# A change to a kernel

A Trainium2 kernel in Tile for eight cores. Each change is traced through the code before it is run; then its result is given, and at the end why.

## The inputs

From the reference program:

~~~python
D_MODEL = 1024
BATCH = 1
SEQ = 256
DEPTH = 1
MEM_LEN = 256
D_RNN = D_MODEL
LRU_HEADS = 16
LRU_HEAD_DIM = D_RNN // LRU_HEADS
LRU_CONV = 4
LRU_C = 8.0
D_CONV = D_MODEL
CONF_KERNEL = 31
N_BRANCH = 2
D_IN = 2 * D_RNN + 2 * D_CONV + N_BRANCH * D_MODEL
XA_HEADS = 4
XA_HEAD_DIM = D_MODEL // XA_HEADS
N_EXPERTS = 32
TOP_K = 4
D_EXPERT = D_MODEL
SWIGLU_ALPHA = 1.702
SWIGLU_LIMIT = 7.0
MOE_BLOCK = 256
NORM_EPS = 1e-5
kernel_name = "hybrid_rglru_conformer_xattn_moe_encoder"
~~~

The reference program's inputs, by name, type and shape, before any split over the cores:

~~~text
x: bfloat16 [1, 256, 1024]
mem: bfloat16 [1, 256, 1024]
norm_mix_g: bfloat16 [1, 1024]
w_in: bfloat16 [1, 1024, 6144]
b_branch_gate: bfloat16 [1, 2, 1024]
lru_conv_w: bfloat16 [1, 4, 1024]
lru_conv_b: bfloat16 [1, 1024]
lru_w_a: bfloat16 [1, 2, 16, 64, 64]
lru_b_a: bfloat16 [1, 2, 1024]
lru_w_i: bfloat16 [1, 2, 16, 64, 64]
lru_b_i: bfloat16 [1, 2, 1024]
lru_lambda: bfloat16 [1, 2, 1024]
w_rnn_out: bfloat16 [1, 1024, 1024]
conf_dw_w: bfloat16 [1, 31, 1024]
conf_dw_b: bfloat16 [1, 1024]
conf_ln_g: bfloat16 [1, 1024]
conf_ln_b: bfloat16 [1, 1024]
w_conf_out: bfloat16 [1, 1024, 1024]
w_out: bfloat16 [1, 1024, 1024]
norm_xa_g: bfloat16 [1, 1024]
norm_mem_g: bfloat16 [1, 1024]
xa_w_q: bfloat16 [1, 1024, 1024]
xa_w_kv: bfloat16 [1, 1024, 2048]
xa_w_o: bfloat16 [1, 1024, 1024]
norm_ffn_g: bfloat16 [1, 1024]
router_w: bfloat16 [1, 1024, 32]
router_b: bfloat16 [1, 32]
exp_w_up: bfloat16 [1, 32, 1024, 2048]
exp_b_up: bfloat16 [1, 32, 2048]
exp_w_down: bfloat16 [1, 32, 1024, 1024]
exp_b_down: bfloat16 [1, 32, 1024]
final_norm_g: bfloat16 [1024]
~~~

## The kernel

This version passes the check below.

~~~python
import concourse.bass as bass
from concourse import mybir
BF = mybir.dt.bfloat16
F32 = mybir.dt.float32
I32 = mybir.dt.int32
AF = mybir.ActivationFunctionType
ALU = mybir.AluOpType
AX = mybir.AxisListType
ALL = ("core_a", "core_b", "hbm")
RG = [list(range(8))]
EPS = 1e-5
DEBUG = ""
NRING = 6
SLOT = 4096
NTMP = 10
CAP = 64
def input_shard_spec():
    col = (None, None, ALL)
    return {
        "b_branch_gate": col,
        "lru_conv_w": col,
        "lru_conv_b": (None, ALL),
        "lru_w_a": (None, None, ALL, None, None),
        "lru_b_a": col,
        "lru_w_i": (None, None, ALL, None, None),
        "lru_b_i": col,
        "lru_lambda": col,
        "w_rnn_out": col,
        "conf_dw_w": col,
        "conf_dw_b": (None, ALL),
        "conf_ln_g": (None, ALL),
        "conf_ln_b": (None, ALL),
        "w_conf_out": col,
        "w_out": col,
        "norm_xa_g": (None, ALL),
        "xa_w_q": (None, None, ("core_a", "core_b")),
        "xa_w_o": col,
        "norm_ffn_g": (None, ALL),
        "router_w": (None, ALL, None),
        "exp_w_up": (None, ALL, None, None),
        "exp_b_up": (None, ALL, None),
        "exp_w_down": (None, ALL, None, None),
        "exp_b_down": (None, ALL, None),
        "final_norm_g": (ALL,),
    }
def kernel(tc, ins, outs):
    nc = tc.nc
    V, S, G, T = nc.vector, nc.scalar, nc.gpsimd, nc.tensor
    out = outs[0]
    def dep(a, b):
        tc.add_manual_dep(
            a.ins, b.ins.name,
            mybir.DependencyInfo(mybir.DependencyClass.Sync, mybir.DependencyReason.DATA),
            reason="bounded load queue")
    with tc.sbuf_pool(name="cst", bufs=1) as cp, tc.sbuf_pool(name="tmp", bufs=NTMP) as tp, tc.sbuf_pool(name="big", bufs=1) as bp:
        names = [0]
        def sb(shape, dt=F32, pool=cp):
            names[0] += 1
            return pool.tile(shape, dt, name=f"t{names[0]}")
        def tmp(shape, dt=F32):
            return tp.tile(shape, dt, name="tmp")
        def at(off, shape, dt=BF):
            names[0] += 1
            return bp.tile(shape, dt, name=f"b{names[0]}", offset=int(off))
        BX = 0
        M1 = [24832 + i * SLOT for i in range(9)]
        M2 = [24832 + (9 + i) * SLOT for i in range(7)]
        M3 = [24832 + (16 + i) * SLOT for i in range(4)]
        RS = [24832 + (20 + i) * SLOT for i in range(NRING)]
        M4 = [24832 + (20 + NRING + i) * SLOT for i in range(3)]
        st_sb, stg = sb([128, 4]), sb([128, 8, 4])
        yr, yrg = sb([128, 512], BF), at(M3[0], [128, 8, 512])
        sl, slg = [sb([128, 256], BF) for _ in range(2)], [at(M3[2 + a], [128, 8, 256]) for a in range(2)]
        x2p, x2g = [sb([128, 97]) for _ in range(2)], [sb([128, 8, 97]) for _ in range(2)]
        rec = [sb([128, 8, 128], BF) for _ in range(2)]
        x3p, x3g = [sb([128, 65]) for _ in range(2)], [sb([128, 8, 65]) for _ in range(2)]
        mgo, oo = ([sb([128, 256], BF) for _ in range(2)] for _ in range(2))
        x1p = at(BX + 20512, [128, 4, 2, 129], F32)
        ident = sb([128, 128], BF)
        G.memset(ident[:], 0.0)
        G.affine_select(out=ident[:], in_=ident[:], compare_op=ALU.not_equal, fill=1.0, base=0,
                        pattern=[[-1, 128]], channel_multiplier=1)
        mhalf = sb([128, 4])
        V.memset(mhalf[:], -0.5)
        pid = nc.sync.partition_id()
        xt = at(M1[3], [128, 2, 1024])
        nc.sync.dma_start(out=xt[:], in_=ins["x"][0].rearrange("(a p) f -> p a f", p=128))
        R0, R1, R2 = sb([8, 128], BF), sb([50, 128], BF), sb([7, 128], BF)
        row = {}
        n = 0
        for nm, ap, cnt, eng in (
            ("gmix", ins["norm_mix_g"][0].rearrange("(k p) -> k p", p=128), 8, R0),
            ("dw", ins["conf_dw_w"][0], 31, R1),
            ("cw", ins["lru_conv_w"][0], 4, R1), ("cb", ins["lru_conv_b"][:, :], 1, R1),
            ("lam", ins["lru_lambda"][0], 2, R1), ("ba", ins["lru_b_a"][0], 2, R1), ("bi", ins["lru_b_i"][0], 2, R1),
            ("gmem", ins["norm_mem_g"][0].rearrange("(k p) -> k p", p=128), 8, R1),
            ("db", ins["conf_dw_b"][:, :], 1, 0), ("lg", ins["conf_ln_g"][:, :], 1, 0),
            ("lb", ins["conf_ln_b"][:, :], 1, 0), ("bg", ins["b_branch_gate"][0], 2, 0),
            ("gxa", ins["norm_xa_g"][:, :], 1, 0), ("gff", ins["norm_ffn_g"][:, :], 1, 0),
        ):
            n = {"dw": 8, "db": 60}.get(nm, n)
            row[nm] = (n, cnt, ap)
            if eng:
                n0 = n - (0 if eng is R0 else 8)
                (G if nm in ("lam", "ba", "bi", "gmem") else S).dma_start(out=eng[n0:n0 + cnt, :], in_=ap)
            if nm == "cb":
                S.activation(sb([128, 1])[:], mhalf[:, 0:1], AF.Tanh)
            n += cnt
        def small(*nms):
            for nm in nms:
                n, c, ap = row[nm]
                nc.sync.dma_start(out=R2[n - 60:n - 60 + c, :], in_=ap)
        wbd = at(M1[6] + 8960, [128, 4, 128])
        G.memset(wbd[:], 0.0)
        def gatew(gi, nm):
            for h in range(2):
                nc.sync.dma_start(
                    out=wbd[h * 64:(h + 1) * 64, gi:gi + 2, h * 64:(h + 1) * 64],
                    in_=ins[nm][0, :, h].rearrange("z i j -> i z j"))
        wi = at(M1[0], [128, 6, 8, 128])
        wv_in = ins["w_in"][0].rearrange("(k p) (s f) -> p s k f", p=128, s=6)
        def load_wi(s):
            nc.sync.dma_start(out=wi[:, s], in_=wv_in[:, s, :, bass.ds(pid * 128, 128)])
        load_wi(3)
        load_wi(2)
        gatew(0, "lru_w_a")
        load_wi(0)
        gatew(2, "lru_w_i")
        memt = at(M2[0], [128, 2, 1024])
        nc.sync.dma_start(out=memt[:], in_=ins["mem"][0].rearrange("(a p) f -> p a f", p=128))
        load_wi(1)
        small("db", "lg")
        load_wi(4)
        small("lb", "bg")
        load_wi(5)
        small("gxa", "gff")
        def colw(nm, off, rows="(p k) f -> p k f"):
            t = at(off, [128, 8, 128])
            nc.sync.dma_start(out=t[:], in_=ins[nm][0].rearrange(rows, p=128))
            return t
        rw, rbr, fgr, bup, bdn = sb([128, 32], BF), sb([1, 32], BF), sb([1, 128], BF), sb([64, 128], BF), sb([4, 1024], BF)
        wrnn = colw("w_rnn_out", M2[3])
        nc.sync.dma_start(out=rw[:], in_=ins["router_w"][0])
        kvv = ins["xa_w_kv"][0].rearrange("(k p) f -> p k f", p=128)
        wk, wv, wq = at(M2[5], [128, 8, 256]), at(M4[0], [128, 8, 256]), at(M2[6], [128, 8, 256])
        nc.sync.dma_start(out=wk[:], in_=kvv[:, :, bass.ds((pid // 2) * 256, 256)])
        nc.sync.dma_start(out=rbr[:], in_=ins["router_b"][:, :])
        nc.sync.dma_start(out=wv[:], in_=kvv[:, :, bass.ds((pid // 2) * 256 + 1024, 256)])
        nc.sync.dma_start(out=fgr[:], in_=ins["final_norm_g"][:].rearrange("(o f) -> o f", o=1))
        wcf = colw("w_conf_out", M2[3] + 2048)
        nc.sync.dma_start(out=bup[:], in_=ins["exp_b_up"][0].rearrange("e (f p) -> (e f) p", p=128))
        wout = colw("w_out", M2[4])
        nc.sync.dma_start(out=bdn[:], in_=ins["exp_b_down"][0])
        nc.sync.dma_start(out=wq[:], in_=ins["xa_w_q"][0].rearrange("(k p) f -> p k f", p=128))
        wo = colw("xa_w_o", M2[4] + 2048, "(k p) f -> p k f")
        order = RS + [M1[6], M1[7], M1[8]] + M1[0:6] + [M2[0]] + M3 + [M2[3], M2[5], M2[6], M2[1], M2[2]] + M4 + [M2[4]]
        sched = [("u", 0), ("u", 1), ("d", 0), ("u", 2), ("d", 1), ("u", 3), ("d", 2), ("d", 3)]
        bank = {"u": [[] for _ in range(4)], "d": [[] for _ in range(4)]}
        srcs = []
        for kind, e in sched:
            for k in range(8 if kind == "u" else 4):
                if kind == "u":
                    src = ins["exp_w_up"][0, e, k * 128:(k + 1) * 128, :]
                    srcs.append((kind, e, [src[:, 0:1024], src[:, 1024:2048]]))
                else:
                    src = ins["exp_w_down"][0, e, k * 256:(k + 1) * 256, :]
                    srcs.append((kind, e, [src[0:128, :], src[128:256, :]]))
        done, freed = [0], [0]
        def halves_to(n_, ins_=None):
            while done[0] < min(n_, 2 * len(srcs)):
                i, h = divmod(done[0], 2)
                kind, e, src = srcs[i]
                if h == 0:
                    bank[kind][e].append(at(order[i % len(order)], [128, 2, 1024]))
                d = nc.sync.dma_start(out=bank[kind][e][-1][:, h], in_=src[h])
                if ins_ is not None:
                    dep(d, ins_)
                done[0] += 1
        def burst(n_, ins_=None):
            halves_to(min(done[0] + n_, 2 * len(order)), ins_)
        def used():
            freed[0] += 1
            halves_to(2 * (freed[0] + len(order)))
        burst(11)
        identf = sb([128, 128])
        V.tensor_copy(identf[:], ident[:])
        tri = sb([128, 128], BF)
        G.memset(tri[:], 1.0)
        G.affine_select(out=tri[:], in_=tri[:], compare_op=ALU.is_ge, fill=0.0, base=0,
                        pattern=[[1, 128]], channel_multiplier=-1)
        io_i = sb([128, CAP], I32)
        G.iota(io_i[:], pattern=[[1, CAP]], base=1, channel_multiplier=0)
        onesb = sb([128, 128], BF)
        V.memset(onesb[:], 1.0)
        onesf = sb([128, 128])
        V.memset(onesf[:], 1.0)
        iot = sb([128, CAP], BF)
        V.tensor_copy(iot[:], io_i[:])
        vpad = sb([128, 2, 286], BF)
        V.memset(vpad[:], 0.0)
        xpad = sb([128, 2, 259], BF)
        V.memset(xpad[:], 0.0)
        mg, og = ([at(M + a * SLOT, [128, 8, 256]) for a in range(2)] for M in (BX, BX + 8192))
        x1g = at(BX + 16384, [128, 8, 129], F32)
        cc_cm = tc.collective(replica_groups=RG, sems=15,
                              shared_outs=[t[:] for t in (stg, yrg, *slg, *mg, x1g, *og, *x2g, *rec, *x3g)])
        cc = cc_cm.__enter__()
        sem = list(cc.sems)
        H = [slice(a * 128, (a + 1) * 128) for a in range(2)]
        def split(dst, src):
            S.copy(dst[:, 0], src)
            return V.tensor_tensor(dst[:, 1], src, dst[:, 0], op=ALU.subtract)
        DEAL = "R (j k) f -> S (R j) k f"
        def gather(dst, src, pattern="R p f -> S p R f"):
            s = sem.pop()
            dst = dst[:]
            inc = cc.remote_dma_broadcast_einops(dst, src[:], remote_sem=s, repeat=pattern, sizes={"k": 8} if pattern is DEAL else None)
            cc.wait_inc(s, inc, acquire=[dst])
        def pow_m05(dst, src, n_):
            G.tensor_tensor(dst, src, mhalf[:, 0:n_], op=ALU.pow)
        def rstd_of(ss, n_=2):
            t = sb([128, n_])
            r = sb([128, n_])
            V.tensor_scalar(t[:], ss, 1.0 / 1024, EPS, op0=ALU.mult, op1=ALU.add)
            pow_m05(r[:], t[:], n_)
            return r
        fin_dbg = []
        psU_cm = tc.psum_pool(name="psU", bufs=1)
        pu2 = psU_cm.__enter__()
        psA_cm = tc.psum_pool(name="psA", bufs=6)
        pp = psA_cm.__enter__()
        def ps(shape, dt=F32):
            return pp.tile(shape, dt, name="ps")
        def mm(o, l, r, i, n_):
            T.matmul(o, l, r, start=(i == 0), stop=(i == n_ - 1))
        wrm = sb([128, 512], BF)
        V.memset(wrm[:], 0.0)
        pw = ps([128, 512])
        vec = sb([128, 96])
        def rows(R, n, lo):
            p = ps([128, n], BF)
            T.transpose(p[:], R[:], ident[0:n, 0:n])
            V.tensor_copy(vec[:, lo:lo + n], p[:])
        def vc(nm, i=0, w=1):
            return vec[:, row[nm][0] + i:row[nm][0] + i + w]
        hvec = sb([128, 96])
        def hv(nm, i=0, w=1):
            return hvec[:, row[nm][0] + i:row[nm][0] + i + w]
        vecb, hident, dg = sb([128, 64], BF), sb([128, 128], BF), at(M1[6], [128, 35, 128])
        sp, ch, nch = sb([128, 2]), sb([128, 2]), sb([128, 2])
        bro, rwf = sb([128, 160]), sb([128, 32])
        rb, fg = bro[:, 0:32], bro[:, 32:160]
        def prep_vectors():
            V.tensor_scalar(hident[:], ident[:], 0.5, None, op0=ALU.mult)
            V.tensor_copy(vecb[:, 0:58], vec[:, 0:58])
            V.tensor_scalar(hvec[:, 0:58], vec[:, 0:58], 0.5, None, op0=ALU.mult)
            d0 = row["dw"][0] + 16
            G.tensor_tensor(dg[:, 16:31], hident[:].unsqueeze(1).to_broadcast([128, 15, 128]),
                            vecb[:, d0:d0 + 15].unsqueeze(2).to_broadcast([128, 15, 128]), op=ALU.mult)
        def taps(js):
            for j in js:
                V.tensor_scalar(dg[:, j], hident[:], vc("dw", j), None, op0=ALU.mult)
        def taps4():
            V.tensor_tensor(dg[:, 31:35], identf[:].unsqueeze(1).to_broadcast([128, 4, 128]),
                            vc("cw", 0, 4).unsqueeze(2).to_broadcast([128, 4, 128]), op=ALU.mult)
        def prep_lambda():
            u0, u1, u2, u3 = sb([128, 2]), sb([128, 2]), sb([128, 2]), sb([128, 2])
            V.tensor_scalar(u0[:], vc("lam", 0, 2), -1.0, None, op0=ALU.mult)
            V.tensor_tensor(u0[:], u0[:], vc("lam", 0, 2), op=ALU.max)
            S.activation(u1[:], u0[:], AF.Exp, scale=-1.0)
            yield
            V.tensor_scalar(u2[:], u1[:], 1.0, None, op0=ALU.add)
            S.activation(u3[:], u2[:], AF.Ln)
            yield
            V.tensor_scalar(u0[:], u2[:], -1.0, None, op0=ALU.add)
            V.tensor_tensor(u0[:], u1[:], u0[:], op=ALU.subtract)
            V.reciprocal(u2[:], u2[:])
            V.tensor_tensor(u0[:], u0[:], u2[:], op=ALU.mult)
            V.tensor_tensor(u3[:], u3[:], u0[:], op=ALU.add)
            V.tensor_scalar(u0[:], vc("lam", 0, 2), -1.0, 0.0, op0=ALU.mult, op1=ALU.max)
            V.tensor_tensor(sp[:], u0[:], u3[:], op=ALU.add)
            V.tensor_scalar(ch[:], sp[:], -4.0, None, op0=ALU.mult)
            V.tensor_scalar(nch[:], sp[:], 4.0, None, op0=ALU.mult)
            yield
        def prep_rows():
            pb = ps([128, 160])
            T.matmul(pb[:, 0:32], onesb[0:1, :], rbr[:], start=True, stop=True)
            T.matmul(pb[:, 32:160], onesb[0:1, :], fgr[:], start=True, stop=True)
            V.tensor_copy(bro[:], pb[:])
            V.tensor_copy(rwf[:], rw[:])
        def norm_stats(src):
            ss = sb([128, 2])
            junk, jv = tmp([128, 1024], BF), tmp([128, 1024], BF)
            V.tensor_tensor_reduce(out=jv[:], in0=src[:, 1], in1=src[:, 1], scale=1.0, scalar=0.0, op0=ALU.mult, op1=ALU.add, accum_out=ss[:, 1:2])
            S.activation(junk[:], src[:, 0], AF.Square, accum_out=ss[:, 0:1])
            return ss
        def norm_T(src, bs):
            pq = {b: ps([128, 2, 256], BF) for b in bs}
            for b in bs:
                for i in range(2):
                    for a in range(2):
                        k = 2 * b + i
                        T.transpose(pq[b][:, i, a * 128:(a + 1) * 128], src[:, a, k * 128:(k + 1) * 128], ident[:])
            return pq
        def norm_split(pq, gname, o):
            for b in pq:
                for i in range(2):
                    S.activation(o[:, 2 * b + i, 0], pq[b][:, i], AF.Copy, scale=vc(gname, 2 * b + i))
                for i in range(2):
                    kk = 2 * b + i
                    V.scalar_tensor_tensor(o[:, kk, 1], pq[b][:, i], vc(gname, kk), o[:, kk, 0], op0=ALU.mult, op1=ALU.subtract)
        def bcast_rows(cols):
            w = cols.shape[1]
            p = ps([128, w * 128])
            for j in range(w):
                T.matmul(p[:, j * 128:(j + 1) * 128], cols[:, j:j + 1].to_broadcast([128, 128]), identf[:], start=True, stop=True)
            return p
        ET = mybir.EngineType
        order_cm = tc.manual_schedule(engines={ET.PE, ET.DVE, ET.Activation, ET.Pool})
        order_cm.__enter__()
        pidv = nc.vector.partition_id()
        ssx = norm_stats(xt)
        hT = at(M1[4], [128, 8, 2, 256])
        def warm(n):
            p = pu2.tile([128, 512], F32, name="pu")
            for _ in range(n):
                T.matmul(p[:], wrm[:, 0:128], wrm[:], start=True, stop=True)
        warm(4)
        ph = norm_T(xt, range(4))
        rows(R0, 8, 0)
        warm(4)
        xo = sb([128, 2, 128], BF)
        V.tensor_copy(xo[:], xt[:, :, bass.ds(pidv * 128, 128)])
        pxo = ps([128, 256], BF)
        for a in range(2):
            T.transpose(pxo[:, H[a]], xo[:, a], ident[:])
        xT = sb([128, 256])
        S.copy(xT[:], pxo[:])
        rows(R1, 50, 8)
        rx = rstd_of(ssx[:])
        prep_vectors()
        norm_split(ph, "gmix", hT)
        lam_steps = prep_lambda()
        next(lam_steps)
        rbc = sb([128, 256])
        def zacc(p, s, lo=0, hi=16):
            for i in range(lo, hi):
                mm(p[:], wi[:, s, i // 2], hT[:, i // 2, i % 2], i, 16)
        def zout(p):
            o = tmp([128, 256])
            V.tensor_tensor(o[:], p[:], rbc[:], op=ALU.mult)
            return o
        pzg = ps([128, 256])
        zacc(pzg, 3)
        prb = bcast_rows(rx)
        next(lam_steps)
        S.copy(rbc[:], prb[:])
        taps(range(0, 6))
        zg = zout(pzg)
        pzv = ps([128, 256])
        zacc(pzv, 2)
        thg = tmp([128, 256])
        S.activation(thg[:], zg[:], AF.Tanh, scale=0.5)
        taps(range(6, 14))
        zv = zout(pzv)
        vf = tmp([128, 256])
        V.scalar_tensor_tensor(vf[:], thg[:], 1.0, zv[:], op0=ALU.add, op1=ALU.mult)
        pzr = ps([128, 256])
        zacc(pzr, 0)
        split(vpad[:, :, 15:271], vf[:])
        taps(range(14, 16))
        taps4()
        next(lam_steps)
        zr = zout(pzr)
        split(xpad[:, :, 2:258], zr[:])
        pc, pxc = ps([128, 256]), ps([128, 256])
        xc, xcs = sb([128, 256]), sb([128, 2, 256], BF)
        def conv(lo, hi):
            for j in range(lo, hi):
                mm(pc[:], dg[:, j // 2], vpad[:, j % 2, j // 2:j // 2 + 256], j, 62)
        mT = at(M2[1], [128, 8, 2, 256])
        norm_split(norm_T(memt, (0, 1)), "gmem", mT)
        conv(0, 16)
        for i in range(8):
            mm(pxc[:], dg[:, 31 + i // 2], xpad[:, i % 2, i // 2:i // 2 + 256], i, 8)
        V.tensor_scalar(xc[:], pxc[:], vc("cb"), None, op0=ALU.add)
        split(xcs, xc[:])
        conv(16, 26)
        pr, pi = ps([128, 2, 256]), ps([128, 2, 256])
        for pz, w0 in ((pr, 0), (pi, 2)):
            for z in range(2):
                for q in range(2):
                    mm(pz[:, z], wbd[:, w0 + z], xcs[:, q], q, 2)
        rows(R2, 7, 60)
        V.tensor_scalar(hvec[:, 60:67], vec[:, 60:67], 0.5, None, op0=ALU.mult)
        conv(26, 62)
        ssm = sb([128, 2])
        mjunk = tmp([128, 1024], BF)
        V.tensor_tensor_reduce(out=mjunk[:], in0=memt[:, 0], in1=memt[:, 0], scale=1.0, scalar=0.0, op0=ALU.mult, op1=ALU.add, accum_out=ssm[:, 0:1])
        thr, thi = tmp([128, 2, 256]), tmp([128, 2, 256])
        av, qv = tmp([128, 2, 256]), tmp([128, 2, 256])
        for z in range(2):
            S.activation(thr[:, z], pr[:, z], AF.Tanh, scale=0.5, bias=hv("ba", z))
        for z in range(2):
            S.activation(av[:, z], thr[:, z], AF.Exp, scale=ch[:, z:z + 1], bias=ch[:, z:z + 1])
        for z in range(2):
            S.activation(qv[:, z], thr[:, z], AF.Tanh, scale=nch[:, z:z + 1], bias=nch[:, z:z + 1])
        for z in range(2):
            S.activation(thi[:, z], pi[:, z], AF.Tanh, scale=0.5, bias=hv("bi", z))
        a2, uu = tmp([128, 2, 256]), tmp([128, 2, 256])
        V.tensor_tensor(a2[:], av[:], av[:], op=ALU.mult)
        V.scalar_tensor_tensor(a2[:], a2[:], 1.0, qv[:], op0=ALU.add, op1=ALU.mult)
        S.activation(a2[:], a2[:], AF.Sqrt)
        for z in range(2):
            V.scalar_tensor_tensor(uu[:, z], thi[:, z], 1.0, xc[:], op0=ALU.add, op1=ALU.mult)
        V.scalar_tensor_tensor(uu[:], uu[:], 0.5, a2[:], op0=ALU.mult, op1=ALU.mult)
        hf, hb = tmp([128, 256]), tmp([128, 258])
        c2 = at(M4[1] + 2048, [128, 2, 256], F32)
        V.tensor_scalar(c2[:, 0], pc[:], vc("db"), None, op0=ALU.add)
        S.activation(c2[:, 1], c2[:, 0], AF.Square)
        S.activation(sb([128, 1])[:], mhalf[:, 0:1], AF.Tanh)
        V.tensor_tensor_scan(hf[:], av[:, 0], uu[:, 0], 0.0, op0=ALU.mult, op1=ALU.add)
        pmem = norm_T(memt, (2, 3))
        pst = ps([128, 4])
        for a in range(2):
            for q in range(2):
                T.matmul(pst[:, 2 * q + a:2 * q + a + 1], c2[:, q, a * 128:(a + 1) * 128], onesf[:, 0:1], start=True, stop=True)
        sent = V.tensor_copy(st_sb[:], pst[:])
        gather(stg, st_sb)
        burst(8, sent)
        pzgr = ps([128, 256])
        zacc(pzgr, 1)
        V.tensor_tensor_scan(hb[:, 256:0:-1], av[:, 1, ::-1], uu[:, 1, ::-1], 0.0, op0=ALU.mult, op1=ALU.add)
        G.tensor_tensor(hf[:], hf[:], hb[:, 1:257], op=ALU.add)
        norm_split(pmem, "gmem", mT)
        S.activation(mjunk[:], memt[:, 1], AF.Square, accum_out=ssm[:, 1:2])
        zgr = zout(pzgr)
        mr = rstd_of(ssm[:])
        tg0, tg1 = (at(M4[2] + 2048 + i * 1024, [128, 256], F32) for i in range(2))
        pz0, pz1 = ps([128, 256]), ps([128, 256])
        zacc(pz0, 4)
        tot = sb([128, 4])
        mv, ab, mq = sb([128, 4]), sb([128, 4]), sb([128, 2])
        sg, tg, ge = tmp([128, 256]), tmp([128, 256]), tmp([128, 256])
        S.activation(sg[:], zgr[:], AF.Square)
        V.tensor_reduce(tot[:], stg[:].rearrange("p r s -> p s r"), axis=AX.X, op=ALU.add)
        V.tensor_scalar(mv[:], tot[:], 1.0 / 1024, None, op0=ALU.mult)
        V.tensor_scalar(sg[:], sg[:], 0.044715, 1.0, op0=ALU.mult, op1=ALU.add)
        V.tensor_tensor(mq[:], mv[:, 0:2], mv[:, 0:2], op=ALU.mult)
        V.tensor_tensor(sg[:], sg[:], zgr[:], op=ALU.mult)
        V.tensor_tensor(mq[:], mv[:, 2:4], mq[:], op=ALU.subtract)
        V.tensor_scalar(mq[:], mq[:], 0.0, EPS, op0=ALU.max, op1=ALU.add)
        pow_m05(ab[:, 0:2], mq[:], 2)
        S.activation(tg[:], sg[:], AF.Tanh, scale=0.7978845608028654)
        V.scalar_tensor_tensor(ge[:], tg[:], 1.0, zgr[:], op0=ALU.add, op1=ALU.mult)
        V.scalar_tensor_tensor(ab[:, 2:4], mv[:, 0:2], -1.0, ab[:, 0:2], op0=ALU.mult, op1=ALU.mult)
        V.scalar_tensor_tensor(hf[:], ge[:], 0.5, hf[:], op0=ALU.mult, op1=ALU.mult)
        sent = split(yr[:].rearrange("p (h t) -> p h t", h=2), hf[:])
        gather(yrg, yr, DEAL)
        KT, Vm, mbs = at(M4[1], [128, 2, 256], F32), at(M4[2], [128, 2, 256], F32), sb([128, 256])
        def keys(p, dt, lo, hi):
            for k in range(lo, hi):
                mm(p[:], wk[:, k // 2, dt * 128:(dt + 1) * 128], mT[:, k // 2, k % 2], k, 16)
        def values(mt):
            p = ps([128, 256])
            for k in range(16):
                mm(p[:], mT[:, k // 2, k % 2, mt * 128:(mt + 1) * 128], wv[:, k // 2], k, 16)
            return p
        def vout(mt, p):
            S.mul(Vm[:, mt], p[:], mr[:, mt:mt + 1])
        mbc = bcast_rows(mr)
        S.copy(mbs[:], mbc[:])
        pk = [ps([128, 256])]
        keys(pk[0], 0, 0, 8)
        pab = bcast_rows(ab)
        keys(pk[0], 0, 8, 16)
        zacc(pz1, 5)
        cn, thn = tmp([128, 256]), tmp([128, 256])
        V.tensor_tensor(cn[:], c2[:, 0], pab[:, 0:256], op=ALU.mult)
        V.tensor_tensor(cn[:], cn[:], pab[:, 256:512], op=ALU.add)
        S.activation(thn[:], cn[:], AF.Tanh, scale=hv("lg"), bias=hv("lb"))
        V.tensor_scalar(cn[:], cn[:], hv("lg"), hv("lb"), op0=ALU.mult, op1=ALU.add)
        for a in range(2):
            V.scalar_tensor_tensor(cn[:, H[a]], thn[:, H[a]], 1.0, cn[:, H[a]], op0=ALU.add, op1=ALU.mult)
            sent = split(sl[a][:].rearrange("p (h t) -> p h t", h=2), cn[:, H[a]])
            gather(slg[a], sl[a], DEAL)
        burst(3, sent)
        z0 = zout(pz0)
        S.activation(tg0[:], z0[:], AF.Tanh, scale=0.5, bias=hv("bg", 0))
        z1 = zout(pz1)
        S.activation(tg1[:], z1[:], AF.Tanh, scale=0.5, bias=hv("bg", 1))
        V.tensor_tensor(KT[:, 0], pk[0][:], mbs[:], op=ALU.mult)
        def mm2(o, w, x, a=None):
            for k in range(16):
                c = (k % 2) * 256 if a is None else (k % 2) * 128
                mm(o[:], w[:, k // 2], x[:, k // 2, c:c + (256 if a is None else 128)], k, 16)
        pya = ps([128, 256])
        mm2(pya, wrnn, yrg)
        V.scalar_tensor_tensor(tg0[:], tg0[:], 1.0, pya[:], op0=ALU.add, op1=ALU.mult)
        def merge(a):
            p = ps([128, 128])
            mm2(p, wcf, slg[a], a)
            V.scalar_tensor_tensor(tg1[:, H[a]], tg1[:, H[a]], 1.0, p[:], op0=ALU.add, op1=ALU.mult)
            V.tensor_tensor(tg0[:, H[a]], tg0[:, H[a]], tg1[:, H[a]], op=ALU.add)
            sent = split(mgo[a][:].rearrange("p (h t) -> p h t", h=2), tg0[:, H[a]])
            gather(mg[a], mgo[a], DEAL)
            return sent
        merge(0)
        sent = merge(1)
        burst(6, sent)
        pk.append(ps([128, 256]))
        keys(pk[1], 1, 0, 16)
        V.tensor_tensor(KT[:, 1], pk[1][:], mbs[:], op=ALU.mult)
        x1T, x1s, sq1 = sb([128, 256]), tmp([128, 256]), tmp([128, 256])
        for a in range(2):
            p = ps([128, 128])
            mm2(p, wout, mg[a], a)
            V.scalar_tensor_tensor(x1T[:, H[a]], p[:], 0.5, xT[:, H[a]], op0=ALU.mult, op1=ALU.add)
            S.activation(sq1[:, H[a]], x1T[:, H[a]], AF.Square)
            V.tensor_scalar(x1s[:, H[a]], x1T[:, H[a]], vc("gxa"), None, op0=ALU.mult)
            hi, lo = (x1p[:, :, a, h * 64:h * 64 + 64].bitcast(BF) for h in range(2))
            xs = x1s[:, H[a]].unsqueeze(1).to_broadcast([128, 4, 128])
            S.copy(hi, xs)
            V.tensor_tensor(lo, xs, hi, op=ALU.subtract)
            pss = ps([128, 1])
            T.matmul(pss[:], sq1[:, H[a]], onesf[:, 0:1], start=True, stop=True)
            sent = V.tensor_copy(x1p[:, :, a, 128], pss[:].to_broadcast([128, 4]))
        s_ = sem.pop()
        inc = cc.remote_dma_broadcast_einops(x1g[:], x1p[:].rearrange("p j a c -> p (j a) c"), remote_sem=s_, rearrange="R p S c -> S p R c")
        cc.wait_inc(s_, inc, acquire=[x1g[:]])
        burst(12, sent)
        vout(0, values(0))
        q_t, PT, Pf = sb([128, 2, 128]), sb([128, 2, 128]), tmp([128, 256])
        prep_rows()
        mx, nb, sm, ri, t1, sc1 = (sb([128, 1]) for _ in range(6))
        dri = sb([128, 128])
        V.tensor_reduce(t1[:], x1g[:, :, 128:129].rearrange("p r s -> p s r"), axis=AX.X, op=ALU.add)
        rs1 = rstd_of(t1[:], 1)
        V.tensor_scalar(sc1[:], rs1[:], 1.0 / 16, None, op0=ALU.mult)
        pq = [ps([128, 128]) for _ in range(2)]
        for dt in range(2):
            for k in range(16):
                mm(pq[dt][:], wq[:, k // 2, dt * 128:(dt + 1) * 128],
                   x1g[:, k // 2, (k % 2) * 64:(k % 2) * 64 + 64].bitcast(BF), k, 16)
            (S.copy if dt else V.tensor_copy)(q_t[:, dt], pq[dt][:])
        psc = ps([128, 256])
        for dt in range(2):
            mm(psc[:], q_t[:, dt], KT[:, dt], dt, 2)
        pv1 = values(1)
        V.tensor_reduce(mx[:], psc[:], axis=AX.X, op=ALU.max)
        V.scalar_tensor_tensor(nb[:], mx[:], -1.0, sc1[:], op0=ALU.mult, op1=ALU.mult)
        S.activation(Pf[:], psc[:], AF.Exp, scale=sc1[:], bias=nb[:], accum_out=sm[:])
        vout(1, pv1)
        V.reciprocal(ri[:], sm[:])
        V.tensor_scalar(dri[:], identf[:], ri[:], None, op0=ALU.mult)
        ppt = [ps([128, 128]) for _ in range(2)]
        for mt in range(2):
            T.matmul(ppt[mt][:], Pf[:, mt * 128:(mt + 1) * 128], dri[:], start=True, stop=True)
            (S.copy if mt else V.tensor_copy)(PT[:, mt], ppt[mt][:])
        for dt in range(2):
            po = ps([128, 128])
            for mt in range(2):
                mm(po[:], Vm[:, mt, dt * 128:(dt + 1) * 128], PT[:, mt], mt, 2)
            sent = split(oo[dt][:].rearrange("p (h t) -> p h t", h=2), po[:])
            gather(og[dt], oo[dt])
        burst(5, sent)
        warm(7)
        pw_ = [ps([128, 128]) for _ in range(2)]
        for dt in range(2):
            for a in range(2):
                for j in range(8):
                    mm(pw_[a][:], wo[:, j // 2 * 2 + dt], og[dt][:, j // 2 * 2 + a, (j % 2) * 128:(j % 2) * 128 + 128], dt * 8 + j, 16)
        x2T, xgf, xgb, sq2 = sb([128, 256]), tmp([128, 256]), sb([128, 256], BF), tmp([128, 256])
        for a in range(2):
            V.tensor_tensor(x2T[:, H[a]], pw_[a][:], x1T[:, H[a]], op=ALU.add)
            V.tensor_scalar(xgf[:, H[a]], x2T[:, H[a]], vc("gff"), None, op0=ALU.mult)
            S.activation(sq2[:, H[a]], x2T[:, H[a]], AF.Square)
            S.activation(xgb[:, H[a]], x2T[:, H[a]], AF.Copy, scale=vc("gff"))
            pxl, ptx = ps([128, 33]), ps([128, 128], BF)
            T.matmul(pxl[:, 0:32], xgf[:, H[a]], rwf[:], start=True, stop=True)
            T.matmul(pxl[:, 32:33], sq2[:, H[a]], onesf[:, 0:1], start=True, stop=True)
            T.transpose(ptx[:], xgb[:, H[a]], ident[:])
            V.tensor_copy(x2p[a][:, 64:97], pxl[:])
            sent = V.tensor_copy(x2p[a][:, 0:64].bitcast(BF), ptx[:])
            gather(x2g[a], x2p[a])
        burst(2 * len(order), sent)
        pxt = ps([128, 2, 128])
        for a in range(2):
            T.transpose(pxt[:, a], x2T[:, H[a]], identf[:])
        x2tok = sb([128, 2, 128])
        S.copy(x2tok[:], pxt[:])
        lgt, m8, msk, ex = sb([128, 2, 32]), sb([128, 2, 8]), sb([128, 2, 32]), sb([128, 2, 32])
        nm, es, ei, rs2 = sb([128, 2]), sb([128, 2]), sb([128, 2]), [None] * 2
        gate, mo, gatef = sb([128, 2, 4], BF), sb([128, 2, 4], BF), sb([128, 2, 4])
        posm = sb([128, 2, 4])
        Sel, SelW = at(BX + 16384, [128, 2, 4, CAP]), at(BX + 17408, [128, 2, 4, CAP])
        hg = at(BX, [128, 8, 4 * CAP])
        pgat = [ps([128, 2, 4 * CAP]) for _ in range(4)]
        def route(a):
            s2, t2 = sb([128, 1]), sb([128, 32])
            V.tensor_reduce(s2[:], x2g[a][:, :, 96:97].rearrange("p r s -> p s r"), axis=AX.X, op=ALU.add)
            rs2[a] = rstd_of(s2[:], 1)
            V.tensor_reduce(t2[:], x2g[a][:, :, 64:96].rearrange("p r s -> p s r"), axis=AX.X, op=ALU.add)
            V.scalar_tensor_tensor(lgt[:, a], t2[:], rs2[a][:], rb, op0=ALU.mult, op1=ALU.add)
            V.max(m8[:, a], lgt[:, a])
            V.tensor_scalar(msk[:, a], lgt[:, a], m8[:, a, 3:4], None, op0=ALU.is_ge)
            V.tensor_copy(mo[:, a], msk[:, a, bass.ds(pidv * 4, 4)])
            ppos = ps([128, 4])
            if a:
                T.matmul(ppos[:], onesb[:], mo[:, 0], start=True, stop=False)
            T.matmul(ppos[:], tri[:], mo[:, a], start=(a == 0), stop=True)
            return ppos
        def select(a, es):
            for e in es:
                (G if a and e == 0 else V).tensor_scalar(Sel[:, a, e], iot[:], posm[:, a, e:e + 1], rs2[a][:], op0=ALU.is_equal, op1=ALU.mult)
        def pick(a):
            for k in range(8):
                T.matmul(pgat[k // 2][:, k % 2], x2g[a][:, k, 0:64].bitcast(BF), Sel[:, a].rearrange("p e c -> p (e c)"),
                         start=(a == 0 and k % 2 == 0), stop=(a == 1 and k % 2 == 1))
                if a and k % 2:
                    (V.tensor_copy if k % 4 == 1 else S.copy)(hg[:, k - 1:k + 1], pgat[k // 2][:])
        warm(7)
        pos0 = route(0)
        warm(3)
        V.tensor_tensor(posm[:, 0], pos0[:], mo[:, 0], op=ALU.mult)
        select(0, range(4))
        pick(0)
        warm(4)
        pos1 = route(1)
        warm(2)
        V.tensor_tensor(posm[:, 1], pos1[:], mo[:, 1], op=ALU.mult)
        select(1, range(4))
        pick(1)
        for a in range(2):
            V.tensor_scalar(nm[:, a:a + 1], m8[:, a, 0:1], -1.0, None, op0=ALU.mult)
            S.activation(ex[:, a], lgt[:, a], AF.Exp, bias=nm[:, a:a + 1])
        V.tensor_tensor(ex[:], ex[:], msk[:], op=ALU.mult)
        V.tensor_reduce(es[:], ex[:], axis=AX.X, op=ALU.add)
        V.reciprocal(ei[:], es[:])
        for a in range(2):
            V.tensor_scalar(gatef[:, a], ex[:, a, bass.ds(pidv * 4, 4)], ei[:, a:a + 1], None, op0=ALU.mult)
        V.tensor_copy(gate[:], gatef[:])
        for a in range(2):
            for e in range(4):
                V.tensor_scalar(SelW[:, a, e], iot[:], posm[:, a, e:e + 1], gatef[:, a, e:e + 1], op0=ALU.is_equal, op1=ALU.mult)
        order_cm.__exit__(None, None, None)
        pcnt, cmax, cmi, csum = ps([1, 8]), sb([1, 1]), sb([1, 1], I32), sb([1, 4])
        T.matmul(pcnt[:], onesb[:, 0:1], mo[:].rearrange("p a e -> p (a e)"), start=True, stop=True)
        V.tensor_copy(csum[:], pcnt[:, 0:4])
        V.tensor_tensor(csum[:], csum[:], pcnt[:, 4:8], op=ALU.add)
        V.tensor_reduce(cmax[:], csum[:], axis=AX.X, op=ALU.max)
        V.tensor_copy(cmi[:], cmax[:])
        gT, SWT = sb([4, 256], BF), at(BX + 18432, [128, 2, 256])
        def gate_T():
            pgt, psw = ps([4, 256], BF), ps([128, 2, 256], BF)
            for a in range(2):
                T.transpose(pgt[:, H[a]], gate[:, a], ident[:])
                for q in range(2):
                    T.transpose(psw[:, q, H[a]], SelW[:, a, 2 * q:2 * q + 2].rearrange("p e c -> p (e c)"), ident[:])
            V.tensor_copy(gT[:], pgt[:])
            S.copy(SWT[:], psw[:])
        acts = [None] * 4
        def up(e):
            pg = pu2.tile([128, 8, CAP], F32, name="pg")
            pu = pu2.tile([128, 8, CAP], F32, name="pu")
            def reg(f):
                return (pg if f < 8 else pu)[:, f % 8]
            for p, f in ((pg, 0), (pu, 8)):
                T.matmul(p[:], bup[:], ident[0:64, e * 16 + f:e * 16 + f + 8].unsqueeze(2).to_broadcast([64, 8, CAP]), start=True, stop=False)
            for k in range(8):
                w = wts[k][:].rearrange("p a b -> p (a b)")
                for f in range(16):
                    T.matmul(reg(f), w[:, f * 128:(f + 1) * 128], hg[:, k, e * CAP:(e + 1) * CAP], start=False, stop=(k == 7 and f % 8 == 7))
                used()
            g1, th, u1, t1_ = (tmp([128, 8, CAP]) for _ in range(4))
            if e < 3:
                act = acts[e] = tmp([128, 8, CAP], BF)[:]
            else:
                acts[e] = at(BX + 20480, [128, 8, 2 * CAP])
                act = acts[e][:, :, CAP:2 * CAP]
                G.memset(acts[e][:, :, 0:CAP], 0.0)
            V.tensor_scalar(g1[:], pg[:], 7.0, None, op0=ALU.min)
            S.activation(th[:], g1[:], AF.Tanh, scale=0.851)
            V.tensor_scalar(u1[:], pu[:], 7.0, -7.0, op0=ALU.min, op1=ALU.max)
            V.scalar_tensor_tensor(t1_[:], th[:], 1.0, g1[:], op0=ALU.add, op1=ALU.mult)
            V.scalar_tensor_tensor(act, u1[:], 1.0, t1_[:], op0=ALU.add, op1=ALU.mult)
        ysb = at(BX + 4096, [128, 8, 2, CAP])
        def down(e):
            py = pb2.tile([128, 8, CAP], F32, name="py")
            for f in range(8):
                w = wts[f // 2][:, f % 2]
                for c in range(8):
                    T.matmul(py[:, c], w[:, c * 128:(c + 1) * 128], acts[e][:, f], start=(f == 0 and c == 0), stop=(f == 7 and c == 7))
                if f % 2:
                    used()
            V.tensor_scalar(ysb[:, :, e % 2], py[:], 0.5, None, op0=ALU.mult)
        def add(y, w, last=False):
            for h in range(2):
                for a in range(2):
                    T.matmul(acc[a][h][:], w[:, H[a]], y[:, h * 512:(h + 1) * 512], start=False, stop=last)
        def combine():
            pt = pb2.tile([128, 8, 128], BF, name="pt")
            for c in range(8):
                T.transpose(pt[:, c], ysb[:, c].rearrange("p e s -> p (e s)"), ident[:])
            y = at(BX + 8192, [128, 1024])
            S.copy(y[:], pt[:].rearrange("p c s -> p (c s)"))
            return y
        y23 = at(BX + 10240, [128, 1024])
        def rows_2():
            pt = pb2.tile([64, 8, 128], BF, name="pt")
            for c in range(8):
                T.transpose(pt[:, c], ysb[:, c, 0], ident[:])
            S.copy(y23[0:64, :], pt[:].rearrange("p c s -> p (c s)"))
        def down_3():
            pl = [pu2.tile([128, 512], F32, name=nm) for nm in ("pg", "pu")]
            for f in range(8):
                w = wts[f // 2][:, f % 2]
                for h in range(2):
                    T.matmul(pl[h][:], acts[3][:, f], w[:, h * 512:(h + 1) * 512], start=(f == 0), stop=(f == 7))
                if f % 2:
                    used()
            S.mul(y23[64:128, 0:512], pl[0][64:128, :], 0.5)
            V.tensor_scalar(y23[64:128, 512:1024], pl[1][64:128, :], 0.5, None, op0=ALU.mult)
            add(y23, SWT[:, 1], True)
        def overflow():
            most = nc.values_load(cmi[0:1, 0:1], min_val=0, max_val=256, skip_runtime_bounds_check_because="a count of 256 tokens")
            sel, selw, swt = (at(BX + i * 512, [p, 256]) for i, p in ((0, 128), (1, 128), (2, CAP)))
            hx, actx, aT = at(BX + 1536, [128, 8, CAP]), at(BX + 2560, [CAP, 1024]), at(BX + 12288, [128, 8, CAP])
            yx = at(BX + 8192, [CAP, 1024])
            brow = at(BX + 13312, [1, 2048])
            def bank4(shape, dt=F32):
                return [pool.tile(shape, dt, name=nm) for pool, nm in ((pu2, "pg"), (pu2, "pu"), (pb2, "py"), (pb2, "pt"))]
            with tc.If(most > CAP, preferred_fallthrough_block=False):
                with tc.For_i(0, 3, 1):
                    V.tensor_scalar(posm[:], posm[:], -float(CAP), None, op0=ALU.add)
                    with tc.For_i(0, 4, 1) as e:
                        w = [at(order[i], [128, 2, 1024]) for i in range(12)]
                        for k in range(8):
                            nc.sync.dma_start(out=w[k][:].rearrange("p a b -> p (a b)"),
                                              in_=ins["exp_w_up"][0, bass.ds(e, 1), k * 128:(k + 1) * 128, :].rearrange("o p f -> p (o f)"))
                        for k in range(4):
                            nc.sync.dma_start(out=w[8 + k][:],
                                              in_=ins["exp_w_down"][0, bass.ds(e, 1), k * 256:(k + 1) * 256, :].rearrange("o (a p) f -> p (o a) f", p=128))
                        nc.sync.dma_start(out=brow[:], in_=ins["exp_b_up"][0, bass.ds(e, 1), :])
                        pick_, _, _, pT = bank4([128, 512])
                        pT = pT[:].bitcast(BF)
                        for a in range(2):
                            c = slice(a * CAP, (a + 1) * CAP)
                            V.tensor_scalar(sel[:, c], iot[:], posm[:, a, bass.ds(e, 1)], rs2[a][:], op0=ALU.is_equal, op1=ALU.mult)
                            V.tensor_scalar(selw[:, c], iot[:], posm[:, a, bass.ds(e, 1)], gatef[:, a, bass.ds(e, 1)], op0=ALU.is_equal, op1=ALU.mult)
                            T.transpose(pT[0:CAP, H[a]], selw[:, c], ident[:])
                            for k in range(8):
                                T.matmul(pick_[:, k * CAP:(k + 1) * CAP], x2g[a][:, k, 0:64].bitcast(BF), sel[:, c],
                                         start=(a == 0 and k == 0), stop=(a == 1 and k == 7))
                        V.tensor_copy(hx[:], pick_[:].rearrange("p (k c) -> p k c", k=8))
                        V.tensor_copy(swt[:], pT[0:CAP, 0:256])
                        pz = bank4([CAP, 512])
                        for q in range(4):
                            T.matmul(pz[q][:], onesb[0:1, 0:CAP], brow[:, q * 512:(q + 1) * 512], start=True, stop=False)
                        for k in range(8):
                            for q in range(4):
                                T.matmul(pz[q][:], hx[:, k], w[k][:].rearrange("p a b -> p (a b)")[:, q * 512:(q + 1) * 512], start=False, stop=(k == 7))
                        for h in range(2):
                            g1, th, u1, t1_ = (tmp([CAP, 512]) for _ in range(4))
                            V.tensor_scalar(g1[:], pz[h][:], 7.0, None, op0=ALU.min)
                            S.activation(th[:], g1[:], AF.Tanh, scale=0.851)
                            V.tensor_scalar(u1[:], pz[2 + h][:], 7.0, -7.0, op0=ALU.min, op1=ALU.max)
                            V.scalar_tensor_tensor(t1_[:], th[:], 1.0, g1[:], op0=ALU.add, op1=ALU.mult)
                            V.scalar_tensor_tensor(actx[:, h * 512:(h + 1) * 512], u1[:], 1.0, t1_[:], op0=ALU.add, op1=ALU.mult)
                        pa, p0, p1, _ = bank4([128, 512])
                        pa = pa[:].bitcast(BF)
                        for f in range(8):
                            T.transpose(pa[:, f * CAP:(f + 1) * CAP], actx[:, f * 128:(f + 1) * 128], ident[0:CAP, 0:CAP])
                        V.tensor_copy(aT[:], pa[:, 0:8 * CAP].rearrange("p (f c) -> p f c", f=8))
                        for f in range(8):
                            for h, p in enumerate((p0, p1)):
                                T.matmul(p[0:CAP, :], aT[:, f], w[8 + f // 2][:, f % 2, h * 512:(h + 1) * 512], start=(f == 0), stop=(f == 7))
                        for h, p in enumerate((p0, p1)):
                            V.tensor_scalar(yx[:, h * 512:(h + 1) * 512], p[0:CAP, :], 0.5, None, op0=ALU.mult)
                        add(yx, swt)
        for kind, e in sched:
            wts = bank[kind][e]
            if kind == "u":
                up(e)
                if e == 0:
                    gate_T()
                    psA_cm.__exit__(None, None, None)
                    psB_cm = tc.psum_pool(name="psB", bufs=1, reuse_waits="tile")
                    pb2 = psB_cm.__enter__()
                    acc = [[pb2.tile([128, 512], F32, name=f"acc{a}{h}") for h in range(2)] for a in range(2)]
            elif e < 3:
                down(e)
                if e == 0:
                    for a in range(2):
                        for h in range(2):
                            T.matmul(acc[a][h][:], gT[:, H[a]], bdn[:, h * 512:(h + 1) * 512], start=True, stop=False)
                if e == 1:
                    y01 = combine()
                if e == 2:
                    rows_2()
                    add(y01, SWT[:, 0])
            else:
                overflow()
                order_cm = tc.manual_schedule(engines={ET.PE, ET.DVE, ET.Activation, ET.Pool})
                order_cm.__enter__()
                epst, dum = sb([128, 1]), sb([128, 1])
                V.memset(epst[:], EPS)
                S.activation(dum[:], posm[:, 0, 0:1], AF.Copy)
                S.activation(dum[:], epst[:], AF.Sqrt)
                down_3()
        part = [at(BX + 4096 + a * 2048, [128, 1024]) for a in range(2)]
        ot = [at(BX + a * 2048, [128, 1024]) for a in range(2)]
        x3, ss3, jk, t3 = sb([128, 2, 128]), sb([128, 2]), sb([128, 128]), sb([128, 2])
        for a in range(2):
            S.copy(part[a][:, 0:512], acc[a][0][:])
            V.tensor_copy(part[a][:, 512:1024], acc[a][1][:])
            sm_ = sem.pop()
            inc = cc.remote_dma_broadcast_einops(rec[a][:], part[a][:], remote_sem=sm_, rearrange="R p (S c) -> S p R c")
            cc.wait_inc(sm_, inc, acquire=[rec[a][:]])
        pwm = pb2.tile([128, 512], F32, name="py")
        for _ in range(8):
            T.matmul(pwm[:], wrm[:, 0:128], wrm[:], start=True, stop=True)
        for a in range(2):
            pf = pu2.tile([128, 128], F32, name="pg" if a else "pu")
            for r in range(8):
                mm(pf[:], ident[:], rec[a][:, r], r, 8)
            V.tensor_tensor(x3[:, a], pf[:], x2tok[:, a], op=ALU.add)
            S.activation(jk[:], x3[:, a], AF.Square, accum_out=x3p[a][:, 64:65])
            V.tensor_tensor(x3p[a][:, 0:64].bitcast(BF), x3[:, a], fg, op=ALU.mult)
            gather(x3g[a], x3p[a])
        for a in range(2):
            V.tensor_reduce(t3[:, a:a + 1], x3g[a][:, :, 64:65].rearrange("p r s -> p s r"), axis=AX.X, op=ALU.add)
            S.activation(t3[:, a:a + 1], t3[:, a:a + 1], AF.Sqrt, scale=1.0 / 1024, bias=epst[:])
        for a in range(2):
            V.reciprocal(t3[:, a:a + 1], t3[:, a:a + 1])
            o, i_ = ot[a][:].rearrange("p (r c) -> p r c", r=8), x3g[a][:, :, 0:64].bitcast(BF)
            V.tensor_scalar(o, i_, t3[:, a:a + 1], None, op0=ALU.mult)
        for a in range(2):
            (S if a else nc.sync).dma_start(out=out[0, a * 128:(a + 1) * 128, :], in_=ot[a][:])
        order_cm.__exit__(None, None, None)
        psB_cm.__exit__(None, None, None)
        psU_cm.__exit__(None, None, None)
        cc_cm.__exit__(None, None, None)
~~~

## The check

Each version is built for the chip and then run in the instruction-level simulator with its race detector on. The run must end, and the outputs must be finite and agree with the reference within bounds. A version can fail by a data race, a semaphore race, a deadlock, NaN or inf, wrong values, a read of memory that it has not written, or a refusal by the build. The simulator fills memory that was never written with NaN and refuses most reads of bytes that still belong to an earlier tile. Tile gives a tile its slot at its first write; tiles of one tag take their slots in the order in which the code first writes them, while other ready work may be reordered; a deadlock over slots is found when the kernel is built.

## Change 1, to the kernel above

~~~diff
--- before.py
+++ after.py
@@ -153,7 +153,7 @@
         nc.sync.dma_start(out=bdn[:], in_=ins["exp_b_down"][0])
         nc.sync.dma_start(out=wq[:], in_=ins["xa_w_q"][0].rearrange("(k p) f -> p k f", p=128))
         wo = colw("xa_w_o", M2[4] + 2048, "(k p) f -> p k f")
-        order = RS + [M1[6], M1[7], M1[8]] + M1[0:6] + [M2[0]] + M3 + [M2[3], M2[5], M2[6], M2[1], M2[2]] + M4 + [M2[4]]
+        order = RS + [M1[3], M1[1], M1[6], M1[7], M1[8], M1[0], M2[0], M1[2], M1[4], M1[5]] + M3 + [M2[3], M2[5], M2[6], M2[1], M2[2]] + M4 + [M2[4]]
         sched = [("u", 0), ("u", 1), ("d", 0), ("u", 2), ("d", 1), ("u", 3), ("d", 2), ("d", 3)]
         bank = {"u": [[] for _ in range(4)], "d": [[] for _ in range(4)]}
         srcs = []
@@ -181,7 +181,7 @@
         def used():
             freed[0] += 1
             halves_to(2 * (freed[0] + len(order)))
-        burst(11)
+        burst(14)
         identf = sb([128, 128])
         V.tensor_copy(identf[:], ident[:])
         tri = sb([128, 128], BF)
@@ -695,8 +695,8 @@
                     used()
             V.tensor_scalar(ysb[:, :, e % 2], py[:], 0.5, None, op0=ALU.mult)
         def add(y, w, last=False):
-            for h in range(2):
-                for a in range(2):
+            for a in range(2):
+                for h in range(2):
                     T.matmul(acc[a][h][:], w[:, H[a]], y[:, h * 512:(h + 1) * 512], start=False, stop=last)
         def combine():
             pt = pb2.tile([128, 8, 128], BF, name="pt")
@@ -831,10 +831,8 @@
         for a in range(2):
             V.tensor_reduce(t3[:, a:a + 1], x3g[a][:, :, 64:65].rearrange("p r s -> p s r"), axis=AX.X, op=ALU.add)
             S.activation(t3[:, a:a + 1], t3[:, a:a + 1], AF.Sqrt, scale=1.0 / 1024, bias=epst[:])
-        for a in range(2):
             V.reciprocal(t3[:, a:a + 1], t3[:, a:a + 1])
-            o, i_ = ot[a][:].rearrange("p (r c) -> p r c", r=8), x3g[a][:, :, 0:64].bitcast(BF)
-            V.tensor_scalar(o, i_, t3[:, a:a + 1], None, op0=ALU.mult)
+            V.tensor_scalar(ot[a][:].rearrange("p (r c) -> p r c", r=8), x3g[a][:, :, 0:64].bitcast(BF), t3[:, a:a + 1], None, op0=ALU.mult)
         for a in range(2):
             (S if a else nc.sync).dma_start(out=out[0, a * 128:(a + 1) * 128, :], in_=ot[a][:])
         order_cm.__exit__(None, None, None)
~~~

### Trace

1. Hunks, in order.
 - `order`: entries 6 to 15 are permuted. Old: M1[6],M1[7],M1[8],M1[0..5],M2[0]. New: M1[3],M1[1],M1[6],M1[7],M1[8],M1[0],M2[0],M1[2],M1[4],M1[5]. This touches `bp` offsets only.
 - `burst(11)` becomes `burst(14)`: three more half-tile loads on the sync queue, with no manual dependency, and every later burst is shifted.
 - `add`: the loops over `a` and `h` are swapped, touching the four `acc` banks.
 - Tail: the two final loops are merged, touching `t3`, `x3g`, `ot`.

2. Is the new list still a set of distinct slots? Counts are 6 + 10 + 4 + 5 + 3 + 1 = 29, as before, and each of M1[0..8] and M2[0] appears once. No two entries overlap, since every tile is 2·1024·2 = 4096 bytes, which is SLOT.

3. First burst by hand. Halves 0 to 11 fill RS[0..5]; halves 12 and 13 go to item 6, `order[6]` = M1[3]. That is where `xt = at(M1[3], [128, 2, 1024])` lives, and its readers are written later: `norm_stats(xt)`, `norm_T(xt, range(4))`, and the copy into `xo`. Does the load overwrite `xt` early? The new tile gets its space at its first write, and the release of `xt` depends on all its accessors, later-written ones included. So the load waits for the two statistics instructions, the transposes and the `xo` copy. Could it instead claim M1[3] before `xt` does? Both are sync DMAs with no input, and `xt` is the earlier one in the code.

4. Does that wait close a cycle? Readers of `xt` need `ident`, `tmp` tiles, PSUM and `pidv`. None needs a load written after `burst(14)`. The load waits, the readers run, the load goes. No cycle here.

5. Second burst, `burst(8, sent)`: halves 14 to 21, items 7 to 10 = M1[1], M1[6], M1[7], M1[8]. M1[1] is inside `wi`, 6·8·128·2 = 12288 bytes over M1[0..2]. `wi` is one tile, so the wait ends only after its last reader, `zacc(pz1, 5)`, which is written later. Can `zacc(pz1, 5)` need something behind that load on sync? On PE it follows `bcast_rows(ab)`, which needs the `stg` gather; that gather is written before the burst. The yrg gather is written after the burst, but its product is first read in `mm2(pya, wrnn, yrg)`, after `zacc(pz1, 5)`. The original's half 18 went to M1[0] in the same burst and carried the same wait. Which queue the remote broadcast uses is not printed, but these orders do not depend on it.

6. M1[6..8] hold `dg` (8960 bytes) and `wbd` (1024). Could the expert tile take M1[6] before `dg` is first written? `dep(d, ins_)` ties it to `sent`, which copies `pst`, and `pst` depends on `pc`, the product of `dg`. That closes it.

7. Later bursts.
 - `burst(3)`: halves 22 to 24, M1[0] and M2[0]. `wi` and `memt` have had their last reads in the code.
 - `burst(6)`: 25 to 30, ending in M1[5]. `hT` was last read in `zacc(pz1, 5)`.
 - `burst(12)`: 31 to 42, through M3, M2[3] and the first half of M2[5]. `yrg`, `slg`, `wrnn`, `wcf` and `wk` are all last read earlier; `keys(pk[1], 1, 0, 16)` precedes.
 - `burst(5)`: 43 to 47, M2[5], M2[6], M2[1]. `wq` and `mT` were last read by the `pq` loop and `values(1)`.
 No load is placed ahead of a reader that depends on it.

8. Wrap: item 29 reuses `order[0]` after the first `used()`; the last, item 47, uses slot 18. Consumption follows `sched`, so item i−29 is always used first. `overflow` takes `order[0..11]`, last held by items 29 to 40, all consumed by then (`up(3)` ends at 39, `down(2)` at 43). Items 44 to 47 sit in slots 15 to 18, M1[5] and M3[0..2], outside the twelve.

9. `add`: each call issues four matmuls into four separate full banks (512 fp32 each). Per bank the sequence of terms is unchanged, and `start=False` clears nothing. The PSUM page of the Trainium skill makes accumulation a matter of the bank's own bits, so crossing order between banks has no effect. `last` still stops each bank once.

10. Tail: for a=0, reduce, Sqrt, reciprocal, scale; then a=1. Vector now waits on ScalarE's Sqrt before the second reduce. Can that hang? Sqrt of a=0 needs only the first reduce and `epst`, and both `x3g` sends are issued in the preceding loop, so no core withholds a send. The DVE page of the Trainium skill says same-engine read-after-write needs a semaphore; Tile supplies these from the `t3` accesses. Shapes and operands are the same expressions, inlined.

11. Forecast: no fault found. The riskiest new access is the unguarded load into M1[3] written before the reads of `xt`; the release of `xt`, which depends on all its accessors, closes it. The residue is a scheduling stall over sync slots not visible in the printed lines. A pass is expected.

Verdict before the run: it passes the check (chance of passing: 88 in 100).

### Result

The version passed the check.

## Why change 1 passed

A near version deadlocked:

~~~text
concourse.bass_interp.DeadlockException: Deadlock detected!
Tile pg_1461 (needed by I-1463, InstMatmult from kernel.py::669) is waiting for a slot of tag 'pg' (without tag= or offset=, a tile's tag is its name) of pool 'psU' (bufs=1); all of that tag's slots are held by pg_1277.
Tile b71_254 (needed by I-320, InstTensorTensor from kernel.py::258) is waiting for a slot of tag 'offset=49408 bytes=8960 bufs=1 align_bytes=32' of pool 'big' (bufs=1); live tiles on the bytes of that tag's free slots: b52_213.
[cut]
~~~

From that version to this one:

~~~diff
--- before.py
+++ after.py
@@ -154,5 +154,5 @@
         nc.sync.dma_start(out=wq[:], in_=ins["xa_w_q"][0].rearrange("(k p) f -> p k f", p=128))
         wo = colw("xa_w_o", M2[4] + 2048, "(k p) f -> p k f")
-        order = RS + [M1[6], M1[7], M1[8]] + M1[0:6] + [M2[0]] + M3 + [M2[3], M2[5], M2[6], M2[1], M2[2]] + M4 + [M2[4]]
+        order = RS + [M1[3], M1[1], M1[6], M1[7], M1[8], M1[0], M2[0], M1[2], M1[4], M1[5]] + M3 + [M2[3], M2[5], M2[6], M2[1], M2[2]] + M4 + [M2[4]]
         sched = [("u", 0), ("u", 1), ("d", 0), ("u", 2), ("d", 1), ("u", 3), ("d", 2), ("d", 3)]
         bank = {"u": [[] for _ in range(4)], "d": [[] for _ in range(4)]}
~~~

The weakest place is the seventh expert tile. `burst(14)` issues halves 0 to 13, so item 6 (halves 12 and 13) loads with `ins_` None: nothing makes it wait for `sent`. In the new `order`, `order[6]` is M1[3], the bytes of `xt`. `xt` has the same offset and size (4096 bytes), so the two share a tag. By the rule given with the check, tiles of one tag are first written in code order: `xt` takes the slot first and the load waits for its readers, none of which needs that load.

The near version kept `burst(14)` with the old `order`, where `order[6]` is M1[6] = 24832 + 6·4096 = 49408. The message names `offset=49408 bytes=8960`, which is `dg` (35·128·2 bytes), blocked by live tile b52_213, the early expert tile. That tile is freed only after `up(0)` uses it; `up(0)` needs `hg`, downstream of the convolution that reads `dg`. The `pg` line is likely the same stall seen later in the experts.

Now M1[6] is item 8, halves 16 and 17 of `burst(8, sent)`, written in the code after the first write of `dg`. Tile keeps the first writes of overlapping tiles placed by offset in program order, so `dg` comes first and the load waits for its last use; `dep(d, ins_)` also holds the load until `sent`, which follows `dg` through `pc`, `c2` and `pst`. In the first kernel `burst(11)` ended inside RS, so the same order held at M1[6].

On a chip. No chip run of this version is shown, and a pass in the simulator leaves that open.

The trace in hindsight. The forecast was right. Steps 3 and 6 decided it: step 3 finds the unguarded load landing on M1[3] behind `xt`, and step 6 asks whether an expert tile could take M1[6] before `dg`, the fault the near version had, and closes it with `dep(d, ins_)`, though the program order of the first writes is enough. Step 3 closed the claim order on "`xt` is the earlier one in the code"; that is enough, since Tile keeps the first writes of overlapping tiles placed by offset in program order. Step 5 left open the queue of the remote broadcast, and step 11 sync slots not visible in the print; the pass does not say which queue that is, but it shows that neither stalls this build. Step 7 does not walk the final `burst(2 * len(order), sent)`, whose slots from item 24 on are the same in both lists.

To carry over. When a prefetch is lengthened or its slot list reordered, find which slot each load now takes, and check that the slot's earlier tenant has its first write earlier in the code, and that none of that tenant's uses needs the load.
